# A change to a kernel

A Trainium2 kernel in Tile. Each change is traced through the code before it is run; then its result is given, and at the end why.

## The inputs

From the reference program:

~~~python
D_MODEL = 1024
BATCH = 1
SEQ = 2048
DEPTH = 1
CHUNK = 64
D_MIX = D_MODEL
HEAD_DIM = 64
N_HEADS_A = 8
N_HEADS_B = 8
D_A = N_HEADS_A * HEAD_DIM
D_B = N_HEADS_B * HEAD_DIM
SG_BLOCK = 128
Q_BLOCK = 128
D_FF = 2816
CONV_W = 3
EPS = 1e-6
D_IN = 2 * D_A + 3 * D_B + N_HEADS_B
kernel_name = "hymba_gmlp_fox_convffn"
_drawn_inputs = setup_inputs
def setup_inputs(seed: int = 0) -> dict:
    key = jax.random.key(seed)
    ks = jax.random.split(key, 14)
    L = DEPTH
    nrm = jax.random.normal
    return {
        "x": nrm(ks[0], (BATCH, SEQ, D_MODEL), jnp.float32),
        "norm_mix_g": 1.0 + 0.02 * nrm(ks[1], (L, D_MODEL), jnp.float32),
        "w_in": nrm(ks[2], (L, D_MODEL, D_IN), jnp.float32) * D_MODEL ** -0.5,
        "f_bias": 3.0 + 0.5 * nrm(ks[3], (L, N_HEADS_B), jnp.float32),
        "sg_ln_g": 1.0 + 0.02 * nrm(ks[4], (L, N_HEADS_A, HEAD_DIM), jnp.float32),
        "sg_w": nrm(ks[5], (L, N_HEADS_A, SG_BLOCK, SG_BLOCK), jnp.float32) * SG_BLOCK ** -0.5,
        "sg_b": 1.0 + 0.1 * nrm(ks[6], (L, N_HEADS_A, SG_BLOCK), jnp.float32),
        "w_out": nrm(ks[7], (L, D_MIX, D_MODEL), jnp.float32) * D_MIX ** -0.5,
        "norm_ffn_g": 1.0 + 0.02 * nrm(ks[8], (L, D_MODEL), jnp.float32),
        "w_up": nrm(ks[9], (L, D_MODEL, 2 * D_FF), jnp.float32) * D_MODEL ** -0.5,
        "w_conv": nrm(ks[10], (L, CONV_W, 2 * D_FF), jnp.float32) * CONV_W ** -0.5,
        "b_conv": 0.02 * nrm(ks[11], (L, 2 * D_FF), jnp.float32),
        "w_down": nrm(ks[12], (L, D_FF, D_MODEL), jnp.float32) * D_FF ** -0.5,
        "norm_final_g": 1.0 + 0.02 * nrm(ks[13], (D_MODEL,), jnp.float32),
    }
def setup_inputs(seed=0):
    import zlib
    import numpy as np
    out = dict(_drawn_inputs(seed))
    spreads = {}
    factors = {'norm_mix_g': 3.347,
     'sg_ln_g': 7.966,
     'norm_ffn_g': 12.255,
     'b_conv': 24.799,
     'norm_final_g': 20.645,
     'sg_b': 2.865}
    for name, (base, spread) in spreads.items():
        noise = np.random.default_rng([zlib.crc32(name.encode()), seed]).standard_normal(out[name].shape)
        drawn = base * np.exp(spread * noise) if base else spread * noise
        out[name] = __import__('jax').numpy.asarray(drawn.astype(out[name].dtype))
    for name, factor in factors.items():
        out[name] = (out[name] * factor).astype(out[name].dtype)
    return out
~~~

## The kernel

This version passes the check below.

~~~python
from contextlib import ExitStack
import concourse.bass as bass
import concourse.tile as tile
from concourse import mybir
from concourse.masks import make_identity
from concourse._compat import with_exitstack
F32 = mybir.dt.float32
F32R = mybir.dt.float32r
BF16 = mybir.dt.bfloat16
AF = mybir.ActivationFunctionType
ALU = mybir.AluOpType
AX = mybir.AxisListType
PSUM = bass.MemoryType.PSUM
DRAM = bass.MemoryType.DRAM
P = 128
S = 2048
D = 1024
KC = D // P
DFF = 2816
NF = DFF // P
HALF = 1024
TB = 512
EPS = 1e-6
BIG = 1e30
DEPTH = {"tp": 2, "raw": 2}
def f32(ap):
    return ap.bitcast(F32)
class Block:
    def __init__(self, ctx, tc, a):
        self.ctx, self.tc, self.nc, self.a = ctx, tc, tc.nc, a
        self.uid = 0
        self.bufs = {}
        self.depth = dict(DEPTH)
    def nm(self, s):
        self.uid += 1
        return f"{s}_{self.uid}"
    def til(self, pool, shape, dt, tag, bufs=None):
        n = self.bufs.setdefault((pool, tag), bufs or self.depth.get(tag))
        kw = {} if n is None else {"bufs": n}
        return pool.tile(shape, dt, tag=tag, name=self.nm(tag), **kw)
    def bufs_for(self, **kw):
        self.depth.update(kw)
    def cast_pool(self, out, in_):
        self.nc.gpsimd.tensor_scalar(out, in_, 1.0, 0.0, ALU.mult, ALU.add)
    def load_unit(self, src, inner, eng=None):
        nc = self.nc
        raw = self.til(self.wpool, [P, 1024], F32, "raw")
        hi = self.til(self.wpool, [P, 1024], F32R, "whi")
        lo = self.til(self.wpool, [P, 1024], F32R, "wlo")
        v = lambda t: t.rearrange("p (a b) -> p a b", b=inner)
        nc.sync.dma_start(v(raw), src)
        self.cast_pool(hi, raw)
        (eng or nc.vector).tensor_tensor(lo, raw, f32(hi), op=ALU.subtract)
        return v(hi), v(lo)
    def rms_scale(self, pool, src, junk):
        nc = self.nc
        ss = self.til(pool, [P, 1], F32, "ss")
        nc.scalar.activation(junk, src, AF.Square, accum_out=ss)
        rs = self.til(pool, [P, 1], F32, "rs")
        nc.vector.tensor_scalar(rs, ss, 1.0 / D, EPS, ALU.mult, ALU.add)
        r = self.til(pool, [P, 1], F32, "rstd")
        nc.gpsimd.tensor_tensor(r, rs, self.mhalf[:, 0:1], op=ALU.pow)
        return r
    def transpose_split(self, pp, tag, rows, c, g, hi, lo):
        nc = self.nc
        ps = self.til(pp, [P, TB], F32, tag)
        for i in range(4):
            nc.tensor.transpose(ps[:, i * P:(i + 1) * P], rows[i][:, c * P:(c + 1) * P], self.ident)
        if g is None:
            nc.scalar.activation(hi, ps, AF.Copy)
            nc.vector.tensor_tensor(lo, ps, f32(hi), op=ALU.subtract)
        else:
            nc.scalar.activation(hi, ps, AF.Copy, scale=g)
            nc.vector.scalar_tensor_tensor(lo, ps, g, f32(hi), op0=ALU.mult, op1=ALU.subtract)
    def mm3(self, ps, ah, al, bh, bl, first=True, last=True):
        n = len(ah)
        mm = self.nc.tensor.matmul
        for k in range(n):
            mm(ps, lhsT=ah[k], rhs=bh[k], start=first and k == 0, stop=False)
            mm(ps, lhsT=ah[k], rhs=bl[k], start=False, stop=False)
            mm(ps, lhsT=al[k], rhs=bh[k], start=False, stop=last and k == n - 1)
    def constants(self):
        nc, a = self.nc, self.a
        cp = self.cpool = self.ctx.enter_context(self.tc.tile_pool(name="const", bufs=1))
        self.ident = cp.tile([P, P], F32, name="ident")
        make_identity(nc, self.ident)
        self.mhalf = cp.tile([P, 64], F32, name="mhalf")
        nc.gpsimd.memset(self.mhalf, -0.5)
        self.colA = cp.tile([P, 112], F32, name="colA")
        self.colB = cp.tile([P, 96], F32, name="colB")
        self.halo = cp.tile([P, 2 * NF, 2], F32, name="halo")
        nc.gpsimd.memset(self.halo, 0.0)
        with self.tc.tile_pool(name="cst", bufs=1) as st, self.tc.tile_pool(name="cps", bufs=1, space=PSUM) as pp:
            r0 = st.tile([112, P], F32, name="r0")
            r1 = st.tile([96, P], F32, name="r1")
            cv = a["w_conv"][0].rearrange("w (c p) -> w c p", p=P)
            nc.sync.dma_start(r0[0:8, :], a["norm_mix_g"][0].rearrange("(c p) -> c p", p=P))
            nc.sync.dma_start(r0[8:16, :], a["norm_ffn_g"][0].rearrange("(c p) -> c p", p=P))
            nc.sync.dma_start(r0[16:24, :], a["sg_b"][0])
            nc.sync.dma_start(r0[24:68, :], cv[0])
            nc.sync.dma_start(r0[68:112, :], cv[1])
            nc.sync.dma_start(r1[0:44, :], cv[2])
            nc.sync.dma_start(r1[44:88, :], a["b_conv"][0].rearrange("(c p) -> c p", p=P))
            nc.sync.dma_start(r1[88:96, :], a["sg_b"][0])
            p0 = pp.tile([P, 112], F32, name="p0")
            p1 = pp.tile([P, 96], F32, name="p1")
            nc.tensor.transpose(p0, r0, self.ident[:112, :112])
            nc.tensor.transpose(p1, r1, self.ident[:96, :96])
            nc.vector.tensor_copy(self.colA, p0)
            nc.vector.tensor_copy(self.colB, p1)
        self.g_mix = self.colA[:, 0:8]
        self.g_ffn = self.colA[:, 8:16]
        self.sgb = self.colA[:, 16:24]
        self.cw0 = self.colA[:, 24:68]
        self.cw1 = self.colA[:, 68:112]
        self.cw2 = self.colB[:, 0:44]
        self.cb = self.colB[:, 44:88]
    def scratch(self):
        dp = self.ctx.enter_context(self.tc.tile_pool(name="dram", bufs=1, space=DRAM))
        t = lambda n, s: [dp.tile(s, F32, name=f"{n}{i}") for i in range(2)]
        self.qh = t("qh", [8, 64, HALF])
        self.ql = t("ql", [8, 64, HALF])
        self.kh = t("kh", [8, 64, HALF])
        self.kl = t("kl", [8, 64, HALF])
        self.cn = t("cn", [8, 2, HALF])
        self.cc = t("cc", [8, 2, HALF])
        self.vd = t("vd", [HALF, 8, P])
        self.mixh = [dp.tile([D, TB], F32, name=f"mixh{i}") for i in range(4)]
        self.mixl = [dp.tile([D, TB], F32, name=f"mixl{i}") for i in range(4)]
        self.x1 = [dp.tile([TB, D], F32, name=f"x1_{i}") for i in range(4)]
    def phase_a(self):
        tc = self.tc
        with ExitStack() as es:
            self.tpool = es.enter_context(tc.tile_pool(name="hT", bufs=2))
            sp = es.enter_context(tc.tile_pool(name="apool", bufs=2))
            kp = es.enter_context(tc.tile_pool(name="aconst", bufs=1))
            pp = es.enter_context(tc.tile_pool(name="aps", bufs=1, space=PSUM))
            self.a_consts(kp, sp, pp)
            hT = [self.a_norm(0, b, sp, pp) for b in range(2)]
            for half in range(2):
                hT = self.a_half(half, hT, sp, kp, pp)
    def a_consts(self, kp, sp, pp):
        nc, a = self.nc, self.a
        w_in = a["w_in"][0].rearrange("(c p) n -> p c n", p=P)
        self.w_in = w_in
        wfr = kp.tile([P, 8, 8], F32, name="wfr")
        nc.sync.dma_start(wfr, w_in[:, :, 2560:2568])
        self.wf = kp.tile([P, 8, 16], F32R, name="wf")
        nc.vector.tensor_copy(self.wf[:, :, 0:8], wfr)
        nc.vector.tensor_tensor(self.wf[:, :, 8:16], wfr, f32(self.wf[:, :, 0:8]), op=ALU.subtract)
        self.fb = kp.tile([P, 8], F32, name="fb")
        nc.sync.dma_start(self.fb, a["f_bias"].broadcast_to([P, 8]))
        self.lng = kp.tile([P, 512], F32, name="lng")
        nc.sync.dma_start(self.lng, a["sg_ln_g"].rearrange("l h d -> l (h d)").broadcast_to([P, 512]))
        self.tri = kp.tile([P, 896], F32R, name="tri")
        tf = self.til(sp, [P, 1024], F32, "x", 4)[:, 0:896]
        nc.gpsimd.memset(tf, 1.0)
        nc.gpsimd.affine_select(out=tf, in_=tf, compare_op=ALU.is_ge, fill=0.0, base=-384,
                                pattern=[[1, 896]], channel_multiplier=-1)
        nc.vector.tensor_copy(self.tri, tf)
        self.carry = kp.tile([8, 1], F32, name="carry")
        nc.gpsimd.memset(self.carry, 0.0)
        sw = self.til(sp, [P, 1024], F32, "x", 4)
        nc.sync.dma_start(sw.rearrange("t (h s) -> t h s", h=8), a["sg_w"][0].rearrange("h t s -> t h s"))
        nc.gpsimd.memset(sw.rearrange("t (h s) -> t h s", h=8)[0:64, :, 64:128], 0.0)
        self.swh = kp.tile([P, 8, P], F32R, name="swh")
        self.swl = kp.tile([P, 8, P], F32R, name="swl")
        for q in range(2):
            ps = self.til(pp, [P, TB], F32, "tp", 2)
            for i in range(4):
                h = q * 4 + i
                nc.tensor.transpose(ps[:, i * P:(i + 1) * P], sw[:, h * P:(h + 1) * P], self.ident)
            hi = self.swh[:, 4 * q:4 * q + 4, :].rearrange("p a b -> p (a b)")
            lo = self.swl[:, 4 * q:4 * q + 4, :].rearrange("p a b -> p (a b)")
            nc.scalar.activation(hi, ps, AF.Copy)
            nc.vector.tensor_tensor(lo, ps, f32(hi), op=ALU.subtract)
    def a_norm(self, half, blk, sp, pp):
        nc = self.nc
        xs = []
        for i in range(4):
            t0 = half * HALF + blk * TB + i * P
            x = self.til(sp, [P, D], F32, "x", 4)
            nc.sync.dma_start(x, self.a["x"][0, t0:t0 + P, :])
            junk = self.til(sp, [P, D], BF16, "ln", 4)
            r = self.rms_scale(sp, x, junk)
            nc.gpsimd.tensor_scalar(x, x, r, 0.0, ALU.mult, ALU.add)
            xs.append(x)
        hi = self.til(self.tpool, [P, KC, TB], F32R, "thi", 2)
        lo = self.til(self.tpool, [P, KC, TB], F32R, "tlo", 2)
        for c in range(KC):
            self.transpose_split(pp, "tp", xs, c, self.g_mix[:, c:c + 1], hi[:, c, :], lo[:, c, :])
        return hi, lo
    def a_half(self, half, hT, sp, kp, pp):
        nc = self.nc
        ch = lambda t, sl: [t[:, k, sl] for k in range(KC)]
        for b in range(2):
            self.a_forget(half, b, hT[b], sp, pp)
        for kind, col in (("k", 1536), ("q", 1024)):
            for c in range(4):
                wh, wl = self.load_unit(self.w_in[:, :, col + c * P:col + (c + 1) * P], P)
                for b in range(2):
                    ps = self.til(pp, [P, TB], F32, "mm", 4)
                    self.mm3(ps, ch(wh, slice(0, P)), ch(wl, slice(0, P)),
                             ch(hT[b][0], slice(0, TB)), ch(hT[b][1], slice(0, TB)))
                    hi = self.til(sp, [P, TB], F32R, "st", 6)
                    lo = self.til(sp, [P, TB], F32R, "st", 6)
                    sc = -0.125 if kind == "q" else 1.0
                    nc.scalar.activation(hi, ps, AF.Copy, scale=sc)
                    nc.vector.scalar_tensor_tensor(lo, ps, sc, f32(hi), op0=ALU.mult, op1=ALU.subtract)
                    dh, dl = (self.qh, self.ql) if kind == "q" else (self.kh, self.kl)
                    tsl = slice(b * TB, (b + 1) * TB)
                    nc.sync.dma_start(dh[half][2 * c:2 * c + 2, :, tsl].rearrange("h d t -> (h d) t"), f32(hi))
                    nc.sync.dma_start(dl[half][2 * c:2 * c + 2, :, tsl].rearrange("h d t -> (h d) t"), f32(lo))
        def token_major(col):
            us = [self.load_unit(self.w_in[:, 2 * j:2 * j + 2, col:col + 512], 512) for j in range(4)]
            wh = [us[k // 2][0][:, k % 2, :] for k in range(KC)]
            wl = [us[k // 2][1][:, k % 2, :] for k in range(KC)]
            for t in range(8):
                ps = self.til(pp, [P, TB], F32, "mm", 4)
                tsl = slice((t % 4) * P, (t % 4 + 1) * P)
                self.mm3(ps, ch(hT[t // 4][0], tsl), ch(hT[t // 4][1], tsl), wh, wl)
                yield t, ps
        for t, ps in token_major(2048):
            v = self.til(sp, [P, 8, P], F32R, "vst", 1)
            pv = ps.rearrange("p (h d) -> p h d", h=8)
            nc.scalar.activation(v[:, :, 0:64], pv, AF.Copy)
            nc.vector.tensor_tensor(v[:, :, 64:128], pv, f32(v[:, :, 0:64]), op=ALU.subtract)
            nc.sync.dma_start(self.vd[half][t * P:(t + 1) * P], f32(v))
        u = self.til(kp, [P, 8, TB], F32, "u", 1)
        for t, ps in token_major(0):
            nc.scalar.activation(u[:, t, :], ps, AF.Gelu)
        vh = vl = None
        nxt = []
        for t, ps in token_major(512):
            if t % 4 == 0:
                vh = self.til(kp, [P, 4, TB], F32R, "vnh", 1)
                vl = self.til(kp, [P, 4, TB], F32R, "vnl", 1)
            self.a_layernorm(ps, vh[:, t % 4, :], vl[:, t % 4, :], sp)
            if t % 4 == 3:
                if half == 0:
                    nxt.append(self.a_norm(1, t // 4, sp, pp))
                self.a_gate(u[:, t - 3:t + 1, :], vh, vl, pp)
                self.a_mix(half * 2 + t // 4, u[:, t - 3:t + 1, :], sp, pp)
        return nxt
    def a_mix(self, blk, u, sp, pp):
        for c in range(4):
            hi = self.til(sp, [P, TB], F32R, "st", 6)
            lo = self.til(sp, [P, TB], F32R, "st", 6)
            self.transpose_split(pp, "tp", [u[:, i, :] for i in range(4)], c, None, hi, lo)
            cs = slice(c * P, (c + 1) * P)
            self.nc.sync.dma_start(self.mixh[blk][cs, :], f32(hi))
            self.nc.sync.dma_start(self.mixl[blk][cs, :], f32(lo))
    def a_gate(self, u, vh, vl, pp):
        nc = self.nc
        for h in range(8):
            ps = self.til(pp, [P, 4, 64], F32, "gt", 2)
            hs = slice(h * 64, (h + 1) * 64)
            nc.tensor.matmul(ps, lhsT=self.swh[:, h, :], rhs=vh[:, :, hs], start=True, stop=False)
            nc.tensor.matmul(ps, lhsT=self.swh[:, h, :], rhs=vl[:, :, hs], start=False, stop=False)
            nc.tensor.matmul(ps, lhsT=self.swl[:, h, :], rhs=vh[:, :, hs], start=False, stop=True)
            nc.vector.scalar_tensor_tensor(u[:, :, hs], ps, self.sgb[:, h:h + 1], u[:, :, hs],
                                           op0=ALU.add, op1=ALU.mult)
    def a_layernorm(self, ps, vh, vl, sp):
        nc = self.nc
        h3 = lambda t: t.rearrange("p (h d) -> p h d", h=8)
        v = self.til(sp, [P, TB], F32, "ln", 4)
        nc.scalar.activation(v, ps, AF.Gelu)
        st = self.til(sp, [P, 8], F32, "lns", 6)
        nc.vector.tensor_reduce(st, h3(v), axis=AX.X, op=ALU.add)
        mu = self.til(sp, [P, 8], F32, "lns", 6)
        nc.vector.tensor_scalar(mu, st, 1.0 / 64, None, ALU.mult)
        bc = lambda t: t.unsqueeze(2).broadcast_to([P, 8, 64])
        nc.vector.tensor_tensor(h3(v), h3(v), bc(mu), op=ALU.subtract)
        sq = self.til(sp, [P, TB], F32, "ln", 4)
        nc.scalar.activation(sq, v, AF.Square)
        s2 = self.til(sp, [P, 8], F32, "lns", 6)
        nc.vector.tensor_reduce(s2, h3(sq), axis=AX.X, op=ALU.add)
        nc.vector.tensor_scalar(s2, s2, 1.0 / 64, EPS, ALU.mult, ALU.add)
        r = self.til(sp, [P, 8], F32, "lns", 6)
        nc.gpsimd.tensor_tensor(r, s2, self.mhalf[:, 0:8], op=ALU.pow)
        nc.vector.tensor_tensor(h3(v), h3(v), bc(r), op=ALU.mult)
        nc.gpsimd.tensor_tensor(v, v, self.lng, op=ALU.mult)
        self.cast_pool(vh, v)
        nc.vector.tensor_tensor(vl, v, f32(vh), op=ALU.subtract)
    def a_forget(self, half, b, hT, sp, pp):
        nc = self.nc
        pl = self.til(pp, [16, TB], F32, "gt", 2)
        for k in range(KC):
            nc.tensor.matmul(pl, lhsT=self.wf[:, k, :], rhs=hT[0][:, k, :], start=k == 0, stop=False)
            nc.tensor.matmul(pl, lhsT=self.wf[:, k, :], rhs=hT[1][:, k, :], start=False, stop=k == KC - 1)
        lg = self.til(sp, [16, TB], F32, "ln", 4)
        nc.scalar.activation(lg, pl, AF.Copy)
        pt = self.til(pp, [P, 4, 16], F32, "gt", 2)
        for i in range(4):
            nc.tensor.transpose(pt[:, i, :], lg[:, i * P:(i + 1) * P], self.ident[:16, :16])
        t = lambda: self.til(sp, [P, 4, 8], F32, "fs", 12)
        z0, z = t(), t()
        nc.vector.tensor_copy(z0, pt[:, :, 8:16])
        nc.vector.tensor_tensor(z, pt[:, :, 0:8], z0, op=ALU.add)
        nc.vector.tensor_tensor(z, z, self.fb.unsqueeze(1).broadcast_to([P, 4, 8]), op=ALU.add)
        az, e, u, d, ru, lu = t(), t(), t(), t(), t(), t()
        nc.scalar.activation(az, z, AF.Abs)
        nc.scalar.activation(e, az, AF.Exp, scale=-1.0)
        nc.vector.tensor_scalar(u, e, 1.0, None, ALU.add)
        nc.vector.scalar_tensor_tensor(d, u, -1.0, e, op0=ALU.add, op1=ALU.subtract)
        nc.vector.reciprocal(ru, u)
        nc.vector.tensor_tensor(d, d, ru, op=ALU.mult)
        nc.scalar.activation(lu, u, AF.Ln)
        nc.vector.tensor_tensor(lu, lu, d, op=ALU.subtract)
        nc.vector.scalar_tensor_tensor(lu, z, 0.0, lu, op0=ALU.min, op1=ALU.subtract)
        lh = self.til(sp, [P, 4, 8], F32R, "fr", 4)
        ll = self.til(sp, [P, 4, 8], F32R, "fr", 4)
        nc.vector.tensor_copy(lh, lu)
        nc.vector.tensor_tensor(ll, lu, f32(lh), op=ALU.subtract)
        pc = self.til(pp, [8, TB], F32, "gt", 2)
        for i in range(4):
            w = self.tri[:, 384 - P * i:384 - P * i + TB]
            nc.tensor.matmul(pc, lhsT=lh[:, i, :], rhs=w, start=i == 0, stop=False)
            nc.tensor.matmul(pc, lhsT=ll[:, i, :], rhs=w, start=False, stop=i == 3)
        c = self.til(sp, [8, TB], F32, "ln", 4)
        nc.vector.tensor_scalar(c, pc, self.carry, None, ALU.add)
        nc.vector.tensor_copy(self.carry, c[:, TB - 1:TB])
        tsl = slice(b * TB, (b + 1) * TB)
        for sc, dst in ((1.0, self.cc), (-1.0, self.cn)):
            rh = self.til(sp, [8, TB], F32R, "st", 6)
            rl = self.til(sp, [8, TB], F32R, "st", 6)
            nc.scalar.activation(rh, c, AF.Copy, scale=sc)
            nc.vector.scalar_tensor_tensor(rl, c, sc, f32(rh), op0=ALU.mult, op1=ALU.subtract)
            nc.sync.dma_start(dst[half][:, 0, tsl], f32(rh))
            nc.sync.dma_start(dst[half][:, 1, tsl], f32(rl))
    def phase_bc(self):
        tc = self.tc
        with ExitStack() as es:
            cp = es.enter_context(tc.tile_pool(name="cpool", bufs=1))
            pp = es.enter_context(tc.tile_pool(name="bcps", bufs=1, space=PSUM))
            with ExitStack() as eb:
                bp = eb.enter_context(tc.tile_pool(name="bpool", bufs=1))
                kp = eb.enter_context(tc.tile_pool(name="bconst", bufs=1))
                self.b_consts(kp)
                for _ in self.b_half(0, bp, pp):
                    pass
                fill = self.c_half(0, cp, pp)
                for _ in self.b_half(1, bp, pp):
                    next(fill, None)
                for _ in fill:
                    pass
            for _ in self.c_half(1, cp, pp):
                pass
    def b_consts(self, kp):
        nc = self.nc
        self.nrow = 10
        self.bufs_for(s=3, t=2, o=1, mm=2)
        mask = self.mask = kp.tile([P, TB], F32, name="mask")
        nc.gpsimd.memset(mask, 0.0)
        nc.gpsimd.affine_select(out=mask, in_=mask, compare_op=ALU.is_ge, fill=BIG, base=384,
                                pattern=[[-1, TB]], channel_multiplier=1)
        self.M1 = [kp.tile([P, TB], F32R, name=f"m1_{j}") for j in range(6)]
        self.T1 = [kp.tile([P, TB], F32R, name=f"t1_{i}") for i in range(2)]
        self.nm1 = self.nt1 = 0
        for m in self.M1:
            nc.gpsimd.memset(f32(m[64:128, :]), 0.0)
            nc.sync.dma_start(f32(m[66:68, :]), self.ones_d)
        for t in self.T1:
            nc.gpsimd.memset(f32(t[64:128, :]), 0.0)
            nc.gpsimd.memset(f32(t[64:66, :]), 1.0)
    def b_half(self, half, bp, pp):
        nc = self.nc
        for h in range(8):
            M1, M2, V = [], [], []
            for j in range(2 * half + 2):
                hf, sl = j // 2, slice((j % 2) * TB, (j % 2 + 1) * TB)
                m1 = self.M1[self.nm1 % 6]
                self.nm1 += 1
                nc.sync.dma_start(f32(m1[0:64, :]), self.kh[hf][h, :, sl])
                nc.sync.dma_start(f32(m1[64:66, :]), self.cc[hf][h, :, sl])
                m2 = self.til(bp, [P, TB], F32R, "m2", 6)
                nc.sync.dma_start(f32(m2[0:64, :]), self.kh[hf][h, :, sl])
                nc.sync.dma_start(f32(m2[64:128, :]), self.kl[hf][h, :, sl])
                v = self.til(bp, [P, 4, P], F32R, "v", 6)
                nc.sync.dma_start(f32(v), self.vd[hf][sl, h, :].rearrange("(c p) d -> p c d", p=P))
                M1.append(m1)
                M2.append(m2)
                V.append(v)
            for tb in (2 * half, 2 * half + 1):
                self.b_piece(h, tb, self.T1[self.nt1 % 2], M1, M2, V, bp, pp)
                self.nt1 += 1
                yield
    def b_piece(self, h, tb, t1, M1, M2, V, bp, pp):
        nc = self.nc
        hf, sl = tb // 2, slice((tb % 2) * TB, (tb % 2 + 1) * TB)
        nc.sync.dma_start(f32(t1[0:64, :]), self.qh[hf][h, :, sl])
        nc.sync.dma_start(f32(t1[66:68, :]), self.cn[hf][h, :, sl])
        t2 = self.til(bp, [P, TB], F32R, "t2", 2)
        nc.sync.dma_start(f32(t2[0:64, :]), self.ql[hf][h, :, sl])
        nc.sync.dma_start(f32(t2[64:128, :]), self.qh[hf][h, :, sl])
        rows = []
        for tt in range(4):
            ts = slice(tt * P, (tt + 1) * P)
            N = tb * TB + (tt + 1) * P
            row = [self.til(bp, [P, HALF], F32, "row", self.nrow) for _ in range(0, N, HALF)]
            mn = self.til(bp, [P, 4], F32, "mn", 6)
            for sb in range(tb + 1):
                n = TB if sb < tb else (tt + 1) * P
                ps = self.til(pp, [P, TB], F32, "s")
                nc.tensor.matmul(ps[:, :n], lhsT=t1[:, ts], rhs=M1[sb][:, :n], start=True, stop=False)
                nc.tensor.matmul(ps[:, :n], lhsT=t2[:, ts], rhs=M2[sb][:, :n], start=False, stop=True)
                init = mn[:, sb - 1:sb] if sb else 3.0e38
                o = (sb % 2) * TB
                dst = row[sb // 2][:, o:o + n]
                if sb < tb:
                    nc.vector.tensor_scalar(dst, ps, 1.0, init, ALU.mult, ALU.min, accum_out=mn[:, sb:sb + 1])
                else:
                    o = 384 - tt * P
                    nc.vector.tensor_tensor_reduce(dst, ps[:, :n], self.mask[:, o:], 1.0, init,
                                                   ALU.add, ALU.min, mn[:, sb:sb + 1])
            sm = self.til(bp, [P, 4], F32, "sm", 6)
            for i, r in enumerate(row):
                n = min(HALF, N - i * HALF)
                nc.scalar.activation(r[:, :n], r[:, :n], AF.Exp, scale=-1.0, bias=mn[:, tb:tb + 1],
                                     accum_out=sm[:, i:i + 1])
            tot = sm[:, 0:1]
            if len(row) == 2:
                tot = sm[:, 2:3]
                nc.vector.tensor_tensor(tot, sm[:, 0:1], sm[:, 1:2], op=ALU.add)
            nc.vector.reciprocal(sm[:, 3:4], tot)
            for i, r in enumerate(row):
                n = min(HALF, N - i * HALF)
                nc.gpsimd.tensor_scalar(r[:, :n], r[:, :n], sm[:, 3:4], 0.0, ALU.mult, ALU.add)
            rows.append(row)
        po = self.til(pp, [P, TB], F32, "o")
        ns = 4 * tb + 4
        for sc in range(ns):
            j = max(0, sc - 4 * tb)
            pt = self.til(pp, [P, TB], F32, "t")
            for tt in range(j, 4):
                nc.tensor.transpose(pt[:, tt * P:(tt + 1) * P],
                                    rows[tt][sc // 8][:, (sc % 8) * P:(sc % 8 + 1) * P], self.ident)
            ph = self.til(bp, [P, TB], F32R, "ph", 3)
            pl = self.til(bp, [P, TB], F32R, "pl", 3)
            c = slice(j * P, TB)
            nc.scalar.activation(ph[:, c], pt[:, c], AF.Copy)
            nc.vector.tensor_tensor(pl[:, c], pt[:, c], f32(ph[:, c]), op=ALU.subtract)
            v = V[sc // 4][:, sc % 4, :]
            nc.tensor.matmul(po[:, c], lhsT=v, rhs=ph[:, c], start=sc == 0, stop=False)
            nc.tensor.matmul(po[:, c], lhsT=v, rhs=pl[:, c], start=False, stop=sc == ns - 1)
        tmp = self.til(bp, [64, TB], F32, "tmp", 1)
        nc.scalar.activation(tmp, po[64:128, :], AF.Copy)
        nc.vector.tensor_tensor(tmp, po[0:64, :], tmp, op=ALU.add)
        oh = self.til(bp, [64, TB], F32R, "oh", 1)
        ol = self.til(bp, [64, TB], F32R, "ol", 1)
        self.cast_pool(oh, tmp)
        nc.gpsimd.tensor_tensor(ol, tmp, f32(oh), op=ALU.subtract)
        cs = slice(512 + h * 64, 512 + (h + 1) * 64)
        nc.sync.dma_start(self.mixh[tb][cs, :], f32(oh))
        nc.sync.dma_start(self.mixl[tb][cs, :], f32(ol))
    def c_half(self, half, cp, pp):
        nc = self.nc
        w_out = self.a["w_out"][0].rearrange("(c p) n -> p c n", p=P)
        for blk in (2 * half, 2 * half + 1):
            mh, ml = [], []
            for k in range(0, KC, 2):
                ks = slice(k * P, (k + 2) * P)
                for lst, src, tag in ((mh, self.mixh, "mhi"), (ml, self.mixl, "mlo")):
                    m = self.til(cp, [P, 2, TB], F32R, tag, 5)
                    nc.sync.dma_start(f32(m), src[blk][ks, :].rearrange("(c p) t -> p c t", p=P))
                    lst += [m[:, 0, :], m[:, 1, :]]
            for col in range(2):
                cs = slice(col * 512, (col + 1) * 512)
                us = [self.load_unit(w_out[:, 2 * j:2 * j + 2, cs], 512, nc.gpsimd) for j in range(4)]
                wh = [us[k // 2][0][:, k % 2, :] for k in range(KC)]
                wl = [us[k // 2][1][:, k % 2, :] for k in range(KC)]
                for t in range(4):
                    ts = slice(t * P, (t + 1) * P)
                    t0 = blk * TB + t * P
                    x = self.til(cp, [P, TB], F32, "x1", 3)
                    nc.sync.dma_start(x, self.a["x"][0, t0:t0 + P, cs])
                    ps = self.til(pp, [P, TB], F32, "mm")
                    self.mm3(ps, [m[:, ts] for m in mh], [m[:, ts] for m in ml], wh, wl)
                    nc.vector.tensor_tensor(x, ps, x, op=ALU.add)
                    nc.sync.dma_start(self.x1[blk][ts, cs], x)
                    yield
    def phase_d(self):
        tc = self.tc
        with ExitStack() as es:
            self.tpool = es.enter_context(tc.tile_pool(name="hT2", bufs=2))
            self.accp = es.enter_context(tc.tile_pool(name="acc", bufs=8))
            dp = es.enter_context(tc.tile_pool(name="dpool", bufs=1))
            pp = es.enter_context(tc.tile_pool(name="dps", bufs=1, space=PSUM))
            self.gfin = self.til(dp, [P, D], F32, "gfin", 1)
            self.nc.sync.dma_start(self.gfin, self.a["norm_final_g"].unsqueeze(0).broadcast_to([P, D]))
            self.bufs_for(mm=3, dn=3, tp=2)
            hT = [self.d_norm(0, b, dp, pp) for b in range(2)]
            for half in range(2):
                hT = self.d_half(half, hT, dp, pp)
    def d_norm(self, half, b, dp, pp):
        nc = self.nc
        rows = []
        for i in range(4):
            x = self.til(dp, [P, D], F32, "h2", 4)
            nc.sync.dma_start(x, self.x1[2 * half + b][i * P:(i + 1) * P, :])
            junk = self.til(dp, [P, D], BF16, "a", 4)
            r = self.rms_scale(dp, x, junk)
            nc.gpsimd.tensor_scalar(x, x, r, 0.0, ALU.mult, ALU.add)
            rows.append(x)
        hi = self.til(self.tpool, [P, KC, TB], F32R, "thi", 2)
        lo = self.til(self.tpool, [P, KC, TB], F32R, "tlo", 2)
        for c in range(KC):
            self.transpose_split(pp, "tp", rows, c, self.g_ffn[:, c:c + 1], hi[:, c, :], lo[:, c, :])
        return hi, lo
    def d_up(self, f, wg, wv, hT, b, dp, pp):
        nc = self.nc
        outs = []
        for ch, (wh, wl) in ((f, wg), (NF + f, wv)):
            ps = self.til(pp, [P, TB], F32, "mm")
            self.mm3(ps, [wh[:, k, :] for k in range(KC)], [wl[:, k, :] for k in range(KC)],
                     [hT[b][0][:, k, :] for k in range(KC)], [hT[b][1][:, k, :] for k in range(KC)])
            t = self.til(dp, [P, TB], F32, "t", 4)
            a = self.til(dp, [P, TB + 2], F32, "a", 4)
            cc = slice(ch, ch + 1)
            nc.scalar.activation(a[:, 2:TB + 2], ps, AF.Copy)
            nc.vector.tensor_copy(a[:, 0:2], self.halo[:, ch, :])
            nc.vector.tensor_copy(self.halo[:, ch, :], a[:, TB:TB + 2])
            nc.scalar.activation(t, ps, AF.Identity, scale=self.cw2[:, cc], bias=self.cb[:, cc])
            nc.vector.scalar_tensor_tensor(t, a[:, 1:TB + 1], self.cw1[:, cc], t, op0=ALU.mult, op1=ALU.add)
            nc.vector.scalar_tensor_tensor(t, a[:, 0:TB], self.cw0[:, cc], t, op0=ALU.mult, op1=ALU.add)
            outs.append(t)
        g, v = outs
        nc.scalar.activation(g, g, AF.Silu)
        nc.vector.tensor_tensor(v, g, v, op=ALU.mult)
        hi = self.til(dp, [P, TB], F32R, "ahi", 6)
        lo = self.til(dp, [P, TB], F32R, "alo", 6)
        self.cast_pool(hi, v)
        nc.vector.tensor_tensor(lo, v, f32(hi), op=ALU.subtract)
        return hi, lo
    def d_down(self, act, dn, acc, pp):
        nc = self.nc
        G = len(act)
        for t in range(4):
            ts = slice(t * P, (t + 1) * P)
            for col in range(2):
                cs = slice(col * 512, (col + 1) * 512)
                ps = self.til(pp, [P, TB], F32, "dn")
                self.mm3(ps, [a[0][:, ts] for a in act], [a[1][:, ts] for a in act],
                         [d[0][:, 0, cs] for d in dn], [d[1][:, 0, cs] for d in dn])
                ac = acc[t][:, cs]
                nc.vector.tensor_tensor(ac, ps, ac, op=ALU.add)
    def d_half(self, half, hT, dp, pp):
        nc = self.nc
        w_up = self.a["w_up"][0].rearrange("(c p) n -> p c n", p=P)
        w_down = self.a["w_down"][0].rearrange("(f p) n -> p f n", p=P)
        acc = []
        for t in range(8):
            x = self.til(self.accp, [P, D], F32, "acc")
            nc.sync.dma_start(x, self.x1[2 * half + t // 4][(t % 4) * P:(t % 4 + 1) * P, :])
            acc.append(x)
        G = 2
        late = None
        nxt = []
        for f0 in range(0, NF, G):
            act = [[], []]
            for f in range(f0, f0 + G):
                wg = self.load_unit(w_up[:, :, f * P:(f + 1) * P], P)
                wv = self.load_unit(w_up[:, :, DFF + f * P:DFF + (f + 1) * P], P)
                for b in range(2):
                    act[b].append(self.d_up(f, wg, wv, hT, b, dp, pp))
                    if late:
                        late()
                        late = None
                    if half == 0 and f == NF - 1:
                        nxt.append(self.d_norm(1, b, dp, pp))
            dn = [self.load_unit(w_down[:, f:f + 1, :], D) for f in range(f0, f0 + G)]
            self.d_down(act[0], dn, acc[0:4], pp)
            late = lambda a=act[1], d=dn: self.d_down(a, d, acc[4:8], pp)
        late()
        for t in range(8):
            t0 = half * HALF + t * P
            o = self.til(dp, [P, D], F32, "h2", 4)
            r = self.rms_scale(dp, acc[t], o)
            nc.vector.scalar_tensor_tensor(o, acc[t], r, self.gfin, op0=ALU.mult, op1=ALU.mult)
            nc.sync.dma_start(self.out[t0:t0 + P, :], o)
        return nxt
@with_exitstack
def block_kernel(ctx, tc, ins, out):
    nc = tc.nc
    b = Block(ctx, tc, ins)
    b.out = out[0]
    b.constants()
    b.scratch()
    dp = ctx.enter_context(tc.tile_pool(name="dram1", bufs=1, space=DRAM))
    b.ones_d = dp.tile([2, TB], F32, name="ones_d")
    with tc.tile_pool(name="onesp", bufs=1) as op:
        ones = op.tile([2, TB], F32, name="ones")
        nc.gpsimd.memset(ones, 1.0)
        nc.sync.dma_start(b.ones_d, ones)
    b.wpool = ctx.enter_context(tc.tile_pool(name="wpool", bufs=5))
    b.phase_a()
    b.phase_bc()
    b.phase_d()
_INS = ["x", "norm_mix_g", "w_in", "f_bias", "sg_ln_g", "sg_w", "sg_b", "w_out",
        "norm_ffn_g", "w_up", "w_conv", "b_conv", "w_down", "norm_final_g"]
def kernel(**inputs):
    import numpy as _np
    import concourse.bacc as _bacc
    import concourse.tile as _tile
    from concourse import mybir as _mybir
    from concourse.bass_utils import run_bass_kernel_spmd as _run
    nc = _bacc.Bacc("TRN2", target_bir_lowering=False, num_devices=1)
    arrays, args = {}, {}
    for name in _INS:
        v = _np.ascontiguousarray(_np.asarray(inputs[name]))
        arrays[f"in_{name}_dram"] = v
        args[name] = nc.dram_tensor(f"in_{name}_dram", v.shape, _mybir.dt.from_np(v.dtype), kind="ExternalInput").ap()
    out = nc.dram_tensor("out_0_dram", (1, S, D), _mybir.dt.float32, kind="ExternalOutput").ap()
    with _tile.TileContext(nc) as tc:
        block_kernel(tc, args, out)
    r = _run(nc, [arrays], core_ids=[0])
    return r.results[0]["out_0_dram"]
~~~

## The check

Each version is built for the chip and then run in the instruction-level simulator with its race detector on. The run must end, and the outputs must be finite and agree with the reference within bounds. A version can fail by a data race, a semaphore race, a deadlock, NaN or inf, wrong values, a read of memory that it has not written, or a refusal by the build. The simulator fills memory that was never written with NaN and refuses most reads of bytes that still belong to an earlier tile. Tile gives a tile its slot at its first write; tiles of one tag take their slots in the order in which the code first writes them, while other ready work may be reordered; a deadlock over slots is found when the kernel is built.

## Change 1, to the kernel above

~~~diff
--- before.py
+++ after.py
@@ -118,10 +118,8 @@
     def scratch(self):
         dp = self.ctx.enter_context(self.tc.tile_pool(name="dram", bufs=1, space=DRAM))
         t = lambda n, s: [dp.tile(s, F32, name=f"{n}{i}") for i in range(2)]
-        self.qh = t("qh", [8, 64, HALF])
-        self.ql = t("ql", [8, 64, HALF])
-        self.kh = t("kh", [8, 64, HALF])
-        self.kl = t("kl", [8, 64, HALF])
+        self.qs = t("qs", [8, P, HALF])
+        self.ks = t("ks", [8, P, HALF])
         self.cn = t("cn", [8, 2, HALF])
         self.cc = t("cc", [8, 2, HALF])
         self.vd = t("vd", [HALF, 8, P])
@@ -204,13 +202,13 @@
                              ch(hT[b][0], slice(0, TB)), ch(hT[b][1], slice(0, TB)))
                     hi = self.til(sp, [P, TB], F32R, "st", 6)
                     lo = self.til(sp, [P, TB], F32R, "st", 6)
-                    sc = -0.125 if kind == "q" else 1.0
+                    sc = 0.125 if kind == "q" else 1.0
                     nc.scalar.activation(hi, ps, AF.Copy, scale=sc)
                     nc.vector.scalar_tensor_tensor(lo, ps, sc, f32(hi), op0=ALU.mult, op1=ALU.subtract)
-                    dh, dl = (self.qh, self.ql) if kind == "q" else (self.kh, self.kl)
-                    tsl = slice(b * TB, (b + 1) * TB)
-                    nc.sync.dma_start(dh[half][2 * c:2 * c + 2, :, tsl].rearrange("h d t -> (h d) t"), f32(hi))
-                    nc.sync.dma_start(dl[half][2 * c:2 * c + 2, :, tsl].rearrange("h d t -> (h d) t"), f32(lo))
+                    dst, rows = (self.qs, (lo, hi)) if kind == "q" else (self.ks, (hi, lo))
+                    for i, r in enumerate(rows):
+                        nc.sync.dma_start(dst[half][2 * c:2 * c + 2, 64 * i:64 * i + 64, b * TB:(b + 1) * TB],
+                                          f32(r).rearrange("(h d) t -> h d t", h=2))
         def token_major(col):
             us = [self.load_unit(self.w_in[:, 2 * j:2 * j + 2, col:col + 512], 512) for j in range(4)]
             wh = [us[k // 2][0][:, k % 2, :] for k in range(KC)]
@@ -337,6 +335,7 @@
                 bp = eb.enter_context(tc.tile_pool(name="bpool", bufs=1))
                 kp = eb.enter_context(tc.tile_pool(name="bconst", bufs=1))
                 self.b_consts(kp)
+                self.bufs_for(s=4, x=1, o=1, mm=2)
                 for _ in self.b_half(0, bp, pp):
                     pass
                 fill = self.c_half(0, cp, pp)
@@ -348,104 +347,142 @@
                 pass
     def b_consts(self, kp):
         nc = self.nc
-        self.nrow = 10
-        self.bufs_for(s=3, t=2, o=1, mm=2)
         mask = self.mask = kp.tile([P, TB], F32, name="mask")
         nc.gpsimd.memset(mask, 0.0)
-        nc.gpsimd.affine_select(out=mask, in_=mask, compare_op=ALU.is_ge, fill=BIG, base=384,
+        nc.gpsimd.affine_select(out=mask, in_=mask, compare_op=ALU.is_ge, fill=-BIG, base=384,
                                 pattern=[[-1, TB]], channel_multiplier=1)
-        self.M1 = [kp.tile([P, TB], F32R, name=f"m1_{j}") for j in range(6)]
-        self.T1 = [kp.tile([P, TB], F32R, name=f"t1_{i}") for i in range(2)]
+        self.rowsel = kp.tile([8, 4, P], F32, name="rowsel")
+        nc.gpsimd.memset(self.rowsel, 1.0)
+        for base, mult in ((0, 1), (1, -1)):
+            nc.gpsimd.affine_select(out=self.rowsel, in_=self.rowsel, compare_op=ALU.is_ge, fill=0.0, base=base,
+                                    pattern=[[-2 * mult, 4], [0, P]], channel_multiplier=mult)
+        ones = kp.tile([P, 64], F32, name="ones64")
+        nc.gpsimd.memset(ones, 1.0)
+        self.ones_r = kp.tile([P, 64], F32R, name="ones_r")
+        nc.vector.tensor_copy(self.ones_r, ones)
+        self.M1 = [kp.tile([P, HALF], F32R, name=f"m1_{j}") for j in range(3)]
+        self.T1 = [kp.tile([P, TB], F32R, name=f"t1_{i}") for i in range(3)]
         self.nm1 = self.nt1 = 0
         for m in self.M1:
             nc.gpsimd.memset(f32(m[64:128, :]), 0.0)
-            nc.sync.dma_start(f32(m[66:68, :]), self.ones_d)
+            nc.gpsimd.memset(f32(m[64:66, :]), 1.0)
+            nc.gpsimd.memset(f32(m[96:104, :]), 1.0)
         for t in self.T1:
             nc.gpsimd.memset(f32(t[64:128, :]), 0.0)
-            nc.gpsimd.memset(f32(t[64:66, :]), 1.0)
+            nc.sync.dma_start(f32(t[66:68, :]), self.ones_d)
     def b_half(self, half, bp, pp):
-        nc = self.nc
+        todo = None
         for h in range(8):
-            M1, M2, V = [], [], []
-            for j in range(2 * half + 2):
-                hf, sl = j // 2, slice((j % 2) * TB, (j % 2 + 1) * TB)
-                m1 = self.M1[self.nm1 % 6]
-                self.nm1 += 1
-                nc.sync.dma_start(f32(m1[0:64, :]), self.kh[hf][h, :, sl])
-                nc.sync.dma_start(f32(m1[64:66, :]), self.cc[hf][h, :, sl])
-                m2 = self.til(bp, [P, TB], F32R, "m2", 6)
-                nc.sync.dma_start(f32(m2[0:64, :]), self.kh[hf][h, :, sl])
-                nc.sync.dma_start(f32(m2[64:128, :]), self.kl[hf][h, :, sl])
-                v = self.til(bp, [P, 4, P], F32R, "v", 6)
-                nc.sync.dma_start(f32(v), self.vd[hf][sl, h, :].rearrange("(c p) d -> p c d", p=P))
-                M1.append(m1)
-                M2.append(m2)
-                V.append(v)
+            kv = [self.b_keys(h, j, bp) for j in range(half + 1)]
             for tb in (2 * half, 2 * half + 1):
-                self.b_piece(h, tb, self.T1[self.nt1 % 2], M1, M2, V, bp, pp)
-                self.nt1 += 1
-                yield
-    def b_piece(self, h, tb, t1, M1, M2, V, bp, pp):
+                q = self.b_max(h, tb, kv, bp, pp)
+                if todo:
+                    self.b_mix(*todo, bp, pp)
+                    yield
+                todo = (h, tb, kv, q)
+        self.b_mix(*todo, bp, pp)
+        yield
+    def b_keys(self, h, j, bp):
+        nc = self.nc
+        m1 = self.M1[self.nm1 % 3]
+        self.nm1 += 1
+        nc.sync.dma_start(f32(m1[0:64, :]), self.ks[j][h, 0:64, :])
+        nc.sync.dma_start(f32(m1[66:68, :]), self.cn[j][h])
+        m2 = self.til(bp, [P, HALF], F32R, "m2", 3)
+        nc.sync.dma_start(f32(m2), self.ks[j][h])
+        v = self.til(bp, [P, 8, P], F32R, "v", 3)
+        nc.sync.dma_start(f32(v), self.vd[j][:, h, :].rearrange("(c p) d -> p c d", p=P))
+        return m1, m2, v
+    def b_max(self, h, tb, kv, bp, pp):
         nc = self.nc
         hf, sl = tb // 2, slice((tb % 2) * TB, (tb % 2 + 1) * TB)
-        nc.sync.dma_start(f32(t1[0:64, :]), self.qh[hf][h, :, sl])
-        nc.sync.dma_start(f32(t1[66:68, :]), self.cn[hf][h, :, sl])
-        t2 = self.til(bp, [P, TB], F32R, "t2", 2)
-        nc.sync.dma_start(f32(t2[0:64, :]), self.ql[hf][h, :, sl])
-        nc.sync.dma_start(f32(t2[64:128, :]), self.qh[hf][h, :, sl])
-        rows = []
+        t1 = self.T1[self.nt1 % 3]
+        self.nt1 += 1
+        nc.sync.dma_start(f32(t1[0:64, :]), self.qs[hf][h, 64:128, sl])
+        nc.sync.dma_start(f32(t1[64:66, :]), self.cc[hf][h, :, sl])
+        t2 = self.til(bp, [P, TB], F32R, "t2", 3)
+        nc.sync.dma_start(f32(t2), self.qs[hf][h, :, sl])
+        mx = self.til(bp, [P, 4], F32, "mx", 3)
         for tt in range(4):
             ts = slice(tt * P, (tt + 1) * P)
-            N = tb * TB + (tt + 1) * P
-            row = [self.til(bp, [P, HALF], F32, "row", self.nrow) for _ in range(0, N, HALF)]
-            mn = self.til(bp, [P, 4], F32, "mn", 6)
+            part = self.til(bp, [P, 4], F32, "part", 4)
             for sb in range(tb + 1):
                 n = TB if sb < tb else (tt + 1) * P
+                o = (sb % 2) * TB
+                m1, m2, _ = kv[sb // 2]
                 ps = self.til(pp, [P, TB], F32, "s")
-                nc.tensor.matmul(ps[:, :n], lhsT=t1[:, ts], rhs=M1[sb][:, :n], start=True, stop=False)
-                nc.tensor.matmul(ps[:, :n], lhsT=t2[:, ts], rhs=M2[sb][:, :n], start=False, stop=True)
-                init = mn[:, sb - 1:sb] if sb else 3.0e38
-                o = (sb % 2) * TB
-                dst = row[sb // 2][:, o:o + n]
+                nc.tensor.matmul(ps[:, :n], lhsT=t1[0:96, ts], rhs=m1[0:96, o:o + n], start=True, stop=False)
+                nc.tensor.matmul(ps[:, :n], lhsT=t2[:, ts], rhs=m2[:, o:o + n], start=False, stop=True)
+                dst = mx[:, tt:tt + 1] if tb == 0 else part[:, sb:sb + 1]
                 if sb < tb:
-                    nc.vector.tensor_scalar(dst, ps, 1.0, init, ALU.mult, ALU.min, accum_out=mn[:, sb:sb + 1])
+                    nc.vector.tensor_reduce(dst, ps, axis=AX.X, op=ALU.max)
                 else:
-                    o = 384 - tt * P
-                    nc.vector.tensor_tensor_reduce(dst, ps[:, :n], self.mask[:, o:], 1.0, init,
-                                                   ALU.add, ALU.min, mn[:, sb:sb + 1])
-            sm = self.til(bp, [P, 4], F32, "sm", 6)
-            for i, r in enumerate(row):
-                n = min(HALF, N - i * HALF)
-                nc.scalar.activation(r[:, :n], r[:, :n], AF.Exp, scale=-1.0, bias=mn[:, tb:tb + 1],
-                                     accum_out=sm[:, i:i + 1])
-            tot = sm[:, 0:1]
-            if len(row) == 2:
-                tot = sm[:, 2:3]
-                nc.vector.tensor_tensor(tot, sm[:, 0:1], sm[:, 1:2], op=ALU.add)
-            nc.vector.reciprocal(sm[:, 3:4], tot)
-            for i, r in enumerate(row):
-                n = min(HALF, N - i * HALF)
-                nc.gpsimd.tensor_scalar(r[:, :n], r[:, :n], sm[:, 3:4], 0.0, ALU.mult, ALU.add)
-            rows.append(row)
+                    junk = self.til(bp, [P, TB], BF16, "junk", 1)
+                    nc.vector.tensor_tensor_reduce(junk[:, :n], ps[:, :n], self.mask[:, 384 - tt * P:], 1.0, -3.0e38,
+                                                   ALU.add, ALU.max, dst)
+            if tb:
+                nc.vector.tensor_reduce(mx[:, tt:tt + 1], part[:, 0:tb + 1], axis=AX.X, op=ALU.max)
+        m8 = self.til(bp, [P, 4, 2], F32R, "m8", 2)
+        nc.vector.tensor_scalar(m8[:, :, 0], mx, -1.0, None, ALU.mult)
+        nc.vector.scalar_tensor_tensor(m8[:, :, 1], mx, -1.0, f32(m8[:, :, 0]), op0=ALU.mult, op1=ALU.subtract)
+        pm = self.til(pp, [8, P], F32, "x")
+        nc.tensor.transpose(pm, f32(m8).rearrange("p a b -> p (a b)"), self.ident)
+        nc.vector.tensor_tensor(t1[96:104, :].rearrange("p (a b) -> p a b", a=4),
+                                pm.unsqueeze(1).broadcast_to([8, 4, P]), self.rowsel, op=ALU.mult)
+        return t1, t2
+    def b_mix(self, h, tb, kv, q, bp, pp):
+        nc = self.nc
+        t1, t2 = q
         po = self.til(pp, [P, TB], F32, "o")
         ns = 4 * tb + 4
+        late = []
+        acc = None
+        def pv():
+            sc, c, ph, pl = late.pop(0)
+            v = kv[sc // 8][2][:, sc % 8, :]
+            nc.tensor.matmul(po[:, c], lhsT=v, rhs=ph[:, c], start=sc == 0, stop=False)
+            nc.tensor.matmul(po[:, c], lhsT=v, rhs=pl[:, c], start=False, stop=sc == ns - 1)
         for sc in range(ns):
             j = max(0, sc - 4 * tb)
-            pt = self.til(pp, [P, TB], F32, "t")
-            for tt in range(j, 4):
-                nc.tensor.transpose(pt[:, tt * P:(tt + 1) * P],
-                                    rows[tt][sc // 8][:, (sc % 8) * P:(sc % 8 + 1) * P], self.ident)
+            c = slice(j * P, TB)
+            m1, m2, _ = kv[sc // 8]
+            ks = slice((sc % 8) * P, (sc % 8 + 1) * P)
+            ps = self.til(pp, [P, TB], F32, "s")
+            nc.tensor.matmul(ps[:, c], lhsT=m1[:, ks], rhs=t1[:, c], start=True, stop=False)
+            nc.tensor.matmul(ps[:, c], lhsT=m2[:, ks], rhs=t2[:, c], start=False, stop=True)
+            if sc == 0:
+                e = acc = self.til(bp, [P, TB], F32, "acc", 2)
+            else:
+                e = self.til(bp, [P, TB], F32, "e", 3)
+            nc.scalar.activation(e[:, c], ps[:, c], AF.Exp)
+            if sc >= 4 * tb:
+                d = e[:, j * P:(j + 1) * P]
+                nc.gpsimd.affine_select(out=d, in_=d, compare_op=ALU.is_ge, fill=0.0, base=0,
+                                        pattern=[[1, P]], channel_multiplier=-1)
             ph = self.til(bp, [P, TB], F32R, "ph", 3)
             pl = self.til(bp, [P, TB], F32R, "pl", 3)
-            c = slice(j * P, TB)
-            nc.scalar.activation(ph[:, c], pt[:, c], AF.Copy)
-            nc.vector.tensor_tensor(pl[:, c], pt[:, c], f32(ph[:, c]), op=ALU.subtract)
-            v = V[sc // 4][:, sc % 4, :]
-            nc.tensor.matmul(po[:, c], lhsT=v, rhs=ph[:, c], start=sc == 0, stop=False)
-            nc.tensor.matmul(po[:, c], lhsT=v, rhs=pl[:, c], start=False, stop=sc == ns - 1)
+            nc.scalar.activation(ph[:, c], e[:, c], AF.Copy)
+            nc.vector.tensor_tensor(pl[:, c], e[:, c], f32(ph[:, c]), op=ALU.subtract)
+            if sc:
+                nc.gpsimd.tensor_tensor(acc[:, c], acc[:, c], e[:, c], op=ALU.add)
+            late.append((sc, c, ph, pl))
+            if len(late) > 1:
+                pv()
+        while late:
+            pv()
+        ah = self.til(bp, [P, TB], F32R, "ph", 3)
+        al = self.til(bp, [P, TB], F32R, "pl", 3)
+        nc.scalar.activation(ah, acc, AF.Copy)
+        nc.vector.tensor_tensor(al, acc, f32(ah), op=ALU.subtract)
+        pr = self.til(pp, [64, TB], F32, "x")
+        nc.tensor.matmul(pr, lhsT=self.ones_r, rhs=ah, start=True, stop=False)
+        nc.tensor.matmul(pr, lhsT=self.ones_r, rhs=al, start=False, stop=True)
+        rc = self.til(bp, [64, TB], F32, "rc", 1)
+        nc.vector.reciprocal(rc, pr)
         tmp = self.til(bp, [64, TB], F32, "tmp", 1)
         nc.scalar.activation(tmp, po[64:128, :], AF.Copy)
         nc.vector.tensor_tensor(tmp, po[0:64, :], tmp, op=ALU.add)
+        nc.gpsimd.tensor_tensor(tmp, tmp, rc, op=ALU.mult)
         oh = self.til(bp, [64, TB], F32R, "oh", 1)
         ol = self.til(bp, [64, TB], F32R, "ol", 1)
         self.cast_pool(oh, tmp)
~~~

### Trace

1. Hunks in order.
 - `scratch`: four DRAM lists become `qs`, `ks`, each [8, 128, 1024] per half.
 - `a_half`: the q scale turns positive. Each `hi`/`lo` goes out as [2, 64, 512] through `f32(r).rearrange("(h d) t -> h d t", h=2)`.
 - `phase_bc`: `bufs_for(s=4, x=1, o=1, mm=2)`, set after `b_consts`.
 - `b_consts`: mask fill -BIG; new `rowsel`, `ones_r`; `M1` is three [128, 1024] tiles, `T1` three [128, 512]; constant rows altered.
 - `b_half`: one piece of delay between `b_max` and `b_mix`, through `todo`.
 - `b_keys`: one `M1[nm1 % 3]`, plus `m2` (3) and `v` (3), per key half.
 - `b_max`: scores into tag `s`, maxima into `mx`/`part`, a transpose in tag `x`, rows 96:104 of `t1`.
 - `b_mix`: scores again in the other orientation, exponent, PV, row sum in tag `x`, reciprocal.

2. Scale and layout. For q, `rows` is `(lo, hi)`, so `qs` rows 0:64 are lo and 64:128 are hi; `ks` is hi then lo. `t1[0:64]` takes `qs[..., 64:128]` = q hi, `m1[0:64]` takes k hi, and `m2`·`t2` gives k hi·q lo + k lo·q hi. All three wanted products are present.

3. Forget rows. `t1[64:66]` = cc meets `m1[64:66]` = 1; `t1[66:68]` = `ones_d` meets `m1[66:68]` = cn = -c. The sum is c_t - c_s, the negation of the old form, as the positive scale requires. Rows 68:96 and 104:128 are zeroed on both sides, so no NaN enters. `m1[66:68]` takes [2, 1024] from `cn[j][h]`, and the shapes agree.

4. Maximum rows. `rowsel` first keeps p - 2a >= 0, then 1 - p + 2a >= 0, so p is 2a or 2a+1. `m8` flattened has index 2a+b, and the transposed `pm` row 2a+b lands in column block a. With `m1[96:104]` = 1, every query receives -max as hi plus lo. `b_max` multiplies only rows 0:96, so it does not see an old maximum. The vector write has one PSUM input and one SBUF input and starts at partition 96.

5. Store pattern. The SBUF source now has dim 0 stepping 64 partitions and dim 1 stepping one partition. The Trainium skill's DMA page warns that an SBUF-side pattern whose non-leading dimension steps whole partitions builds and runs but mis-addresses on trn2. That is a chip fault in the printed lines: the d steps would run along one partition's row. How the simulator treats the pattern is not visible, so this stays open as a second finding.

6. PSUM. In `phase_bc`, s=4, x=1, o=1, mm=2 makes 8 banks, all of them. `pm` [8,128] and `pr` [64,512] share tag `x`, each within 2 KiB. It fits exactly.

7. SBUF. Constants take about 22 KiB, bpool about 61, cpool 46, wpool 48, well below the limit of about 208 with the small tiles added.

8. Lifetimes in half 0. `kv` has one entry per head. Head h+1 loads while `b_mix(h, 1)` is pending: two `m1`/`m2`/`v` sets are live against 3. This closes. `t1` and `t2` have at most two live against 3. The final `b_mix` drains, and `nm1` is 8.

9. Lifetimes in half 1. `kv = [self.b_keys(h, j, bp) for j in range(half + 1)]` makes two sets per head. The order of the code is: keys(0,0), keys(0,1), b_max(0,2), b_max(0,3), b_mix(0,2), then keys(1,0), keys(1,1), b_max(1,2), and only then b_mix(0,3). The last one reads both of head 0's sets. Four sets are therefore live against three.

10. `M1` at that point: head 0 uses indices 8%3=2 and 9%3=0; head 1 uses 10%3=1 and 11%3=2. These are plain tiles, so keys(1,1) overwrites M1[2] in program order before b_mix(0,3) reads it as key half 0. If the run got that far, piece (0,3) would use head 1's keys in its main product: wrong values.

11. `m2` is a pool tag with 3 slots. Let #0, #1 be head 0's and #2, #3 head 1's. #3 needs the slot of #0, released only after b_mix(0,3)'s `matmul(ps[:, c], lhsT=m2[:, ks], ...)`. Could b_mix(0,3) be moved ahead of b_max(1,2)? Its `s` tiles come after those of b_max(1,2) in tag order. `v` #3 is stuck in the same manner.

12. Does b_max(1,2) itself tie up `s`? For tb=2, each tt makes tiles sb=0,1,2. Those with sb=0,1 use kv[0] (#2) and finish. The sb=2 tile is first written by the `t1`·`m1` matmul, needing no `m2`, so it takes a slot; its second matmul then needs #3. tt=0,1,2 leave three such tiles held. At tt=3, sb=0 and 1 pass through the fourth slot and sb=2 keeps it. All four slots are held, so b_mix(0,3)'s first `ps` has none. The cycle is: m2 #3 -> release of #0 -> b_mix(0,3) -> an `s` slot -> b_max(1,2) -> m2 #3. Reordering other ready work opens no way out, and the interleaved `c_half` fill uses `mm`, its own pool and `wpool`, so it releases nothing here.

13. Remaining `b_mix` points. For sc=0, `c` is the full 512, so `acc` is entirely written. The diagonal select keeps t >= s. `late` holds at most two `ph`/`pl` pairs against 3; at the end it drains before `ah`/`al` are made. `e` has 3 slots with readers in order. No second cycle appears.

14. Ranking. The slot cycle in half 1, head 1, is certain on every schedule and is met when the slots are assigned at build time. The overwritten `M1` would show only in a run. The forecast is a deadlock over `m2`/`v` slots; the main doubt is whether the builder objects earlier to the partition-splitting store.

Verdict before the run: it deadlocks (chance of passing: 3 in 100).

### Result

The version deadlocked.

~~~text
DeadlockException: Deadlock detected!
Tile m2_1619_6755 (needed by I-6756, InstDMACopy from kernel.py::392) is waiting for a slot of tag 'm2' of pool 'bpool' (bufs=3); all of that tag's slots are held by m2_1483_6343, m2_1485_6349, m2_1617_6749.
Tile v_1620_6757 (needed by I-6758, InstDMACopy from kernel.py::394) is waiting for a slot of tag 'v' of pool 'bpool' (bufs=3); all of that tag's slots are held by v_1484_6345, v_1486_6351, v_1618_6751.
Tile t2_1809_7371 (needed by I-7372, InstDMACopy from kernel.py::404) is waiting for a slot of tag 't2' of pool 'bpool' (bufs=3); all of that tag's slots are held by t2_1511_6426, t2_1621_6761, t2_1719_7076.
Tile s_1646_6831 (needed by I-6832, InstMatmult from kernel.py::451) is waiting for a slot of tag 's' of pool 'bcps' (bufs=4); all of that tag's slots are held by s_1626_6773, s_1631_6788, s_1636_6803, s_1641_6818.
Tile x1_3077_11478 (needed by I-11479, InstDMACopy from kernel.py::513) is waiting for a slot of tag 'x1' of pool 'cpool' (bufs=3); all of that tag's slots are held by x1_3071_11391, x1_3073_11420, x1_3075_11449.
Tile mm_3076_11451 (needed by I-11452, InstMatmult from kernel.py::79) is waiting for a slot of tag 'mm' of pool 'bcps' (bufs=2); all of that tag's slots are held by mm_3072_11393, mm_3074_11422.
Tile whi_3083_11514 (needed by I-11517, InstTensorScalarPtr from kernel.py::44) is waiting for a slot of tag 'whi' of pool 'wpool' (bufs=5); all of that tag's slots are held by whi_3060_11368, whi_3063_11374, whi_3066_11380, whi_3069_11386, whi_3080_11508.
Tile raw_3088_11525 (needed by I-11528, InstDMACopy from kernel.py::51) is waiting for a slot of tag 'raw' of pool 'wpool' (bufs=2); all of that tag's slots are held by raw_3082_11513, raw_3085_11519.
If the tiles on a line above must be live at the same time, raise bufs= for their tag or give some of them another tag.
  line 651, in kernel: with _tile.TileContext(nc) as tc:
~~~

## Trying a fix

Steps 9 to 12 found it: m2_1619 and v_1620 lack a fourth slot, and s_1626, s_1631, s_1636, s_1641 hold all of `s`. Steps 10 and 5 name two more faults. Repair: four `m2`, `v` and `M1`, modulus included, and stores sliced per head.

~~~diff
--- before.py
+++ after.py
@@ -208,6 +208,7 @@
                     dst, rows = (self.qs, (lo, hi)) if kind == "q" else (self.ks, (hi, lo))
                     for i, r in enumerate(rows):
-                        nc.sync.dma_start(dst[half][2 * c:2 * c + 2, 64 * i:64 * i + 64, b * TB:(b + 1) * TB],
-                                          f32(r).rearrange("(h d) t -> h d t", h=2))
+                        for g in range(2):
+                            nc.sync.dma_start(dst[half][2 * c + g, 64 * i:64 * i + 64, b * TB:(b + 1) * TB],
+                                              f32(r[64 * g:64 * g + 64, :]))
         def token_major(col):
             us = [self.load_unit(self.w_in[:, 2 * j:2 * j + 2, col:col + 512], 512) for j in range(4)]
@@ -361,5 +362,5 @@
         self.ones_r = kp.tile([P, 64], F32R, name="ones_r")
         nc.vector.tensor_copy(self.ones_r, ones)
-        self.M1 = [kp.tile([P, HALF], F32R, name=f"m1_{j}") for j in range(3)]
+        self.M1 = [kp.tile([P, HALF], F32R, name=f"m1_{j}") for j in range(4)]
         self.T1 = [kp.tile([P, TB], F32R, name=f"t1_{i}") for i in range(3)]
         self.nm1 = self.nt1 = 0
@@ -385,11 +386,11 @@
     def b_keys(self, h, j, bp):
         nc = self.nc
-        m1 = self.M1[self.nm1 % 3]
+        m1 = self.M1[self.nm1 % 4]
         self.nm1 += 1
         nc.sync.dma_start(f32(m1[0:64, :]), self.ks[j][h, 0:64, :])
         nc.sync.dma_start(f32(m1[66:68, :]), self.cn[j][h])
-        m2 = self.til(bp, [P, HALF], F32R, "m2", 3)
+        m2 = self.til(bp, [P, HALF], F32R, "m2", 4)
         nc.sync.dma_start(f32(m2), self.ks[j][h])
-        v = self.til(bp, [P, 8, P], F32R, "v", 3)
+        v = self.til(bp, [P, 8, P], F32R, "v", 4)
         nc.sync.dma_start(f32(v), self.vd[j][:, h, :].rearrange("(c p) d -> p c d", p=P))
         return m1, m2, v
~~~

Four sets cover two heads of two key halves; `b_mix(0, 3)` is coded before head 2's loads, so the cycle opens and no `M1` tile is overwritten early. The extra 12 KiB per partition brings the total to about 192 KiB of 208. The remaining risk is in `b_mix`: `AF.Exp` runs on diagonal scores before `affine_select`, where future keys can overflow to inf. The select replaces those values, so a pass is likely unless the simulator objects. Chance of passing: 77 in 100.

The patched version produced NaN or inf.

~~~text
NonfiniteError: dt.float32@s_714_4241_set+256:[[512, 128], [1, 256]]_acted has 1 nonfinite elements, 0.0030517578125%
~~~

### A second try, on top of the first

The deadlock is gone, and a fault that it hid now shows. The message has 1 nonfinite element over [512, 128] by [1, 256] of s_714: 1 of 32768 is the printed percentage. Width 256 from 256 is `c` at `j` = 2, a diagonal chunk, and `_acted` points to `AF.Exp` (likely). There key s also meets earlier queries t < s; their score less the maximum over allowed keys has no upper bound, since `c_t - c_s` is positive. Above about 88.7 fp32 exp gives inf, before `affine_select` can discard it. The change moved masking behind the exponent. A repair must bound the score first. GpSimd cannot reach PSUM, so VectorE clamps only block `j`; later columns hold allowed keys alone. Allowed scores stay near or below zero, so a cap of 60 leaves them alone.

~~~diff
--- before.py
+++ after.py
@@ -456,4 +456,7 @@
             else:
                 e = self.til(bp, [P, TB], F32, "e", 3)
+            if sc >= 4 * tb:
+                dg = ps[:, j * P:(j + 1) * P]
+                nc.vector.tensor_scalar(dg, dg, 60.0, None, ALU.min)
             nc.scalar.activation(e[:, c], ps[:, c], AF.Exp)
             if sc >= 4 * tb:
~~~

The exponent of a capped score is at most exp(60), about 1.1e26, which is finite, and the select then replaces it with zero. The in-place fp32 write in PSUM has one PSUM input, follows the second matmul and precedes the exponent through the tile's dependencies. It needs no slot and no space. What remains is a numeric or race fault in the parts of phase B that no run has yet reached. Chance of passing: 88 in 100.

The patched version passed the check.

The run confirms that the 1 nonfinite element is gone and the whole patch passes; the patched version was not run on a chip. The patch cures both faults for the check: four sets break the slot cycle, and the cap keeps the exponent finite. It gives up space, 12 KiB per partition, and adds one VectorE step per diagonal block. Calling `b_mix` before the next `b_keys` would also open the cycle, by giving up the one-piece delay between heads; that was not run. `M1` and the split stores were not tested alone.

## Why change 1 failed

A slot is given at a tile's first write, in code order within a tag, by the check's stated rule. Before the change, each `b_piece` finished before the next head's loads, so no delayed reader held an older set.

The second rule: masking after an exponent does not bound the exponent. `b_max` takes the maximum over allowed keys only, so in a diagonal block a future key's score can lie far above it. Before the change the mask was added while the scores left PSUM, with a fill of `BIG`, and `AF.Exp` with `scale=-1.0` read values already masked. In `b_mix` the exponent came first and `affine_select` after it. The check objected to the inf itself; no run shows whether the select would have kept it out of the output.

On a chip. The build stops while the instructions are being ordered, so no program exists and nothing reaches a chip.

The trace in hindsight. The forecast of a deadlock was right. Steps 9, 11 and 12 decided it and hold. The 8 PSUM banks and 61 KiB of bpool also recount.

The result settles step 11's question: no reordering let `b_mix(0, 3)` go first. Step 13 looked at the diagonal select for which keys it keeps, and not at the size of the values that the exponent meets before it. That fault showed once the slots were cured.

Step 10 (head 1's keys in `M1[2]`) and step 5 (the partition-splitting store) were mended before any run reached them. The builder stopped at the slot error, so whether it or the simulator refuses that store stays open. The patched version stores each head from its own 64 partitions, with no later dimension that steps partitions.

To carry over. When a software pipeline delays the consumer by one piece, count the live sets at the point where the next head's loads precede the last delayed read, in the loop pass with most sets per head. Do it for pool tags and for hand-rotated tiles, which show no slot wait. When a mask moves behind an exponent, bound the masked entries before the exponent, because a maximum over allowed keys does not bound them.
